# A change to a kernel

A Trainium2 kernel in Tile for eight cores. Each change is traced through the code before it is run; then its result is given, and at the end why.

## The inputs

From the reference program:

~~~python
D_MODEL = 1024
BATCH = 1
SEQ = 1024
DEPTH = 1
D_MIX = D_MODEL
RWKV_WIDTH = D_MIX // 2
RWKV_HEAD = 64
RWKV_HEADS = RWKV_WIDTH // RWKV_HEAD
GMLP_WIDTH = D_MIX - RWKV_WIDTH
GMLP_GROUPS = 8
GMLP_GROUP_DIM = GMLP_WIDTH // GMLP_GROUPS
CHUNK = 128
DECAY_LORA = 64
AAA_LORA = 64
GATE_LORA = 128
D_FF = 2816
RMS_EPS = 1e-6
GN_EPS = 64e-5
LN_EPS = 1e-5
FFN_RES_SCALE = 0.5
D_SHIFT = 3 * RWKV_WIDTH + DECAY_LORA + AAA_LORA + GATE_LORA
D_IN = D_SHIFT + 2 * GMLP_WIDTH
kernel_name = "hymba_rwkv7_gmlp_macaron"
_first_inputs = setup_float32
_narrow_inputs = setup_float32
~~~

The reference program's inputs, by name, type and shape, before any split over the cores:

~~~text
x: bfloat16 [1, 1024, 1024]
ffn1_norm: bfloat16 [1, 1024]
ffn1_w1: bfloat16 [1, 1024, 2816]
ffn1_w3: bfloat16 [1, 1024, 2816]
ffn1_w2: bfloat16 [1, 2816, 1024]
mix_norm: bfloat16 [1, 1024]
w_in: bfloat16 [1, 1024, 2816]
mu_shift: bfloat16 [1, 1792]
w0: bfloat16 [1, 512]
w_lora_up: bfloat16 [1, 64, 512]
a0: bfloat16 [1, 512]
a_lora_up: bfloat16 [1, 64, 512]
g_lora_up: bfloat16 [1, 128, 512]
k_k: bfloat16 [1, 512]
k_a: bfloat16 [1, 512]
r_k: bfloat16 [1, 8, 64]
gn_w: bfloat16 [1, 512]
gn_b: bfloat16 [1, 512]
sgu_ln_g: bfloat16 [1, 512]
sgu_ln_b: bfloat16 [1, 512]
sgu_w: bfloat16 [1, 8, 128, 128]
sgu_b: bfloat16 [1, 8, 128]
w_out: bfloat16 [1, 1024, 1024]
ffn2_norm: bfloat16 [1, 1024]
ffn2_w1: bfloat16 [1, 1024, 2816]
ffn2_w3: bfloat16 [1, 1024, 2816]
ffn2_w2: bfloat16 [1, 2816, 1024]
final_norm: bfloat16 [1024]
~~~

## The kernel

This version passes the check below. Parts that the changes do not touch are left out, as marked.

~~~python
from concourse import mybir
import concourse.bass as bass
import concourse.tile as tile
from concourse.replica_groups import get_cc_xor_peer_info
BF = mybir.dt.bfloat16
F32 = mybir.dt.float32
U16 = mybir.dt.uint16
ACT = mybir.ActivationFunctionType
ALU = mybir.AluOpType
AX = mybir.AxisListType.X
M8 = ("core_a", "core_b", "hbm")
GROUPS = [list(range(8))]
KAPPA = -0.6065306597126334
FT = ((0, 128), (128, 128), (256, 96))
def input_shard_spec():
    return {
        "ffn1_w1": (None, None, M8),
        "ffn1_w3": (None, None, M8),
        "ffn1_w2": (None, M8, None),
        "ffn2_w1": (None, None, M8),
        "ffn2_w3": (None, None, M8),
        "ffn2_w2": (None, M8, None),
        "w0": (None, M8),
        "w_lora_up": (None, None, M8),
        "a0": (None, M8),
        "a_lora_up": (None, None, M8),
        "g_lora_up": (None, None, M8),
        "k_k": (None, M8),
        "k_a": (None, M8),
        "r_k": (None, M8, None),
        "gn_w": (None, M8),
        "gn_b": (None, M8),
    }
def bc(ap, n):
    return ap.unsqueeze(1).broadcast_to([ap.shape[0], n, ap.shape[1]])
def bl(ap, n):
    return ap.unsqueeze(2).broadcast_to([ap.shape[0], ap.shape[1], n])
def kernel(tc, ins, outs):
# ... lines 39 to 45 stand in the diff
        ap = es.enter_context(tc.sbuf_pool(name="acts", bufs=1))
        pp = es.enter_context(tc.psum_pool(name="ps", bufs=8))
        def bank(dt=F32):
            return pp.tile([128, 512 if dt == F32 else 1024], dt, name="bank", tag="bank")
        SYNC = mybir.DependencyInfo(mybir.DependencyClass.Sync, mybir.DependencyReason.DATA)
        xin = ins["x"][0]
        n1c = cp.tile([128, 8], BF, name="n1c")
        with nc.allow_non_contiguous_dma(reason="small"):
            D.dma_start(out=n1c[:], in_=ins["ffn1_norm"][0].rearrange("(k p) -> p k", p=128))
        xrt = [ap.tile([128, 4, 1024], BF, name=f"xr{i}", tag=f"part{i}") for i in range(2)]
        xr = [xrt[i // 4][:, i % 4, :] for i in range(8)]
        for i in range(4):
            D.dma_start(out=xr[i], in_=xin[i * 128:(i + 1) * 128, :])
        def load_ffn(n, after=None):
            class Q:
                def dma_start(self, **k):
                    i = nc.sync.dma_start(**k)
                    if after is not None:
                        tc.add_manual_dep(i.ins, after, SYNC, reason="after the exchanges")
            D = Q()
            w1 = wp.tile([128, 8, 352], BF, name=f"w1_{n}", tag="w1")
            w3 = wp.tile([128, 8, 352], BF, name=f"w3_{n}", tag="w3")
            w2 = wp.tile([128, 3, 1024], BF, name=f"w2_{n}", tag="w2")
            s1 = ins[f"ffn{n}_w1"][0].rearrange("(k p) f -> p k f", p=128)
            s3 = ins[f"ffn{n}_w3"][0].rearrange("(k p) f -> p k f", p=128)
            cut = (0, 1, 2, 4, 6, 8) if n == 1 else (0, 8)
            for k0, k1 in zip(cut, cut[1:]):
                D.dma_start(out=w1[:, k0:k1, :], in_=s1[:, k0:k1, :])
                D.dma_start(out=w3[:, k0:k1, :], in_=s3[:, k0:k1, :])
            if n == 1:
                for i in range(4, 8):
                    D.dma_start(out=xr[i], in_=xin[i * 128:(i + 1) * 128, :])
            D.dma_start(out=w2[:, 0:2, :], in_=ins[f"ffn{n}_w2"][0][0:256, :].rearrange("(k p) f -> p k f", p=128))
            D.dma_start(out=w2[0:96, 2, :], in_=ins[f"ffn{n}_w2"][0][256:352, :])
            return w1, w3, w2
        f1 = load_ffn(1)
        xo = ap.tile([128, 1024], BF, name="xo")
        D.dma_start(out=xo[:], in_=xin[bass.ds(pid * 128, 128), :])
        winp = tc.sbuf_pool(name="winp", bufs=1)
# ... lines 85 to 87 left out
        gtmp = {(n, i): wpl.tile([128, 512], d, name=f"{n}{i}") for n, d in (("a1", F32), ("s1", BF), ("a3", BF)) for i in range(2)}
# ... lines 89 to 91 left out
        D.dma_start(out=mixg[:], in_=ins["mix_norm"][0:1, :].broadcast_to([128, 1024]))
        for a in range(0, 8, 2):
            D.dma_start(out=win[:, a:a + 2, :], in_=wsrc[:, a:a + 2, 0:1792])
        wba = wp.tile([128, 8, 672], BF, name="wba")
        hv = cp.tile([128, 10, 64], BF, name="hv")
        W0, A0, KK, KA, RK, GW, GB, MU = 0, 1, 2, 3, 4, 5, 6, 7
        for i, nm in enumerate(("w0", "a0", "k_k", "k_a", "r_k", "gn_w", "gn_b")):
            s = ins[nm][0] if nm == "r_k" else ins[nm]
            D.dma_start(out=hv[:, i, :], in_=s[0:1, :].broadcast_to([128, 64]))
        mus = ins["mu_shift"][0:1, 0:1536].rearrange("o (i h j) -> o i h j", i=3, h=8)
        for i in range(3):
            D.dma_start(out=hv[:, MU + i, :], in_=mus[:, i, bass.ds(pid, 1), :].rearrange("o h j -> o (h j)").broadcast_to([128, 64]))
        mul = cp.tile([128, 2], BF, name="mul")
        with nc.allow_non_contiguous_dma(reason="small"):
            D.dma_start(out=mul[:], in_=ins["mu_shift"][0, 1536:1792].rearrange("(k p) -> p k", p=128))
        wup = cp.tile([128, 128], BF, name="wup")
        G.memset(wup[:], 0.0)
        D.dma_start(out=wup[0:64, 0:64], in_=ins["w_lora_up"][0])
        D.dma_start(out=wup[64:128, 64:128], in_=ins["a_lora_up"][0])
        gup = cp.tile([128, 64], BF, name="gup")
        D.dma_start(out=gup[:], in_=ins["g_lora_up"][0])
        D.dma_start(out=wba[:], in_=wsrc[:, :, 1792:2464])
        wout = wp.tile([128, 8, 1024], BF, name="wout", tag="wout")
        n2g = cp.tile([128, 1024], BF, name="n2g")
        fng = cp.tile([128, 1024], BF, name="fng")
        def late_loads(after):
            for i in (D.dma_start(out=wout[:], in_=ins["w_out"][0].rearrange("(k p) f -> p k f", p=128)),
                      D.dma_start(out=n2g[:], in_=ins["ffn2_norm"][0:1, :].broadcast_to([128, 1024])),
                      D.dma_start(out=fng[:], in_=ins["final_norm"][:].unsqueeze(0).broadcast_to([128, 1024]))):
                tc.add_manual_dep(i.ins, after, SYNC, reason="after the exchanges")
        lng = cp.tile([128, 512], BF, name="lng")
        D.dma_start(out=lng[:], in_=ins["sgu_ln_g"][0:1, :].broadcast_to([128, 512]))
        lnb = cp.tile([128, 512], BF, name="lnb")
        D.dma_start(out=lnb[:], in_=ins["sgu_ln_b"][0:1, :].broadcast_to([128, 512]))
        wsg = ap.tile([128, 8, 128], BF, name="wsg")
        D.dma_start(out=wsg[:], in_=ins["sgu_w"][0].rearrange("g t s -> t g s"))
        sgb8 = cp.tile([8, 128], BF, name="sgb8")
        D.dma_start(out=sgb8[:], in_=ins["sgu_b"][0])
# ... lines 130 to 132 left out
        idn = cp.tile([128, 128], BF, name="idn")
        G.memset(idn[:], 0.0)
        sel(idn[:], [[-1, 128]], 1, 0, ALU.not_equal, 1.0)
        epsc = cp.tile([128, 4], F32, name="epsc")
        for i, e in enumerate((1e-6, 1e-5, 64e-5, 0.0)):
            V.memset(epsc[:, i:i + 1], e)
# ... lines 139 to 146 left out
        class Act:
            def _note(self, i):
                if acts["set"] is not None:
                    tc.add_manual_dep(i.ins, acts["set"], NOSYNC, reason="order")
                acts["prev"].append(i.ins.name)
                return i
            def activation(self, *a, **k):
                return self._note(nc.scalar.activation(*a, **k))
            def copy(self, *a, **k):
                return self._note(nc.scalar.copy(*a, **k))
            def mul(self, *a, **k):
                return self._note(nc.scalar.mul(*a, **k))
        S = Act()
        def act_set(name):
            p = nc.scalar.preload_act_table_set(name)
            for q in acts["prev"]:
                tc.add_manual_dep(p.ins, q, NOSYNC, reason="order")
            if not acts["prev"] and acts["set"] is not None:
                tc.add_manual_dep(p.ins, acts["set"], NOSYNC, reason="order")
            acts["prev"], acts["set"] = [], p.ins.name
        LNEXP, SILU, GELU = "natural_log_exp_and_others", "silu_and_others", "gelu_and_others"
        hT = [[ap.tile([128, 512], BF, name=f"hT{f}_{h}", tag=f"hT{f}_{h}") for h in range(2)] for f in range(3)]
        def up_wide(fw, rhs, th, mid=None):
            us = [(bank(), bank()) for _ in FT]
            for k in range(8):
                if mid is not None:
                    mid(k)
                for (fo, fn), u in zip(FT, us):
                    for w, o in ((fw[0], u[0]), (fw[1], u[1])):
                        T.matmul(o[0:fn, :], lhsT=w[:, k, fo:fo + fn], rhs=rhs(k, th), start=k == 0, stop=k == 7)
            return [(f, FT[f][1], th, us[f][0], us[f][1]) for f in range(3)]
        def up_one(fw, rhs, th, f):
            fo, fn = FT[f]
            u1, u3 = bank(), bank()
            for w, u in ((fw[0], u1), (fw[1], u3)):
                for k in range(8):
                    T.matmul(u[0:fn, :], lhsT=w[:, k, fo:fo + fn], rhs=rhs(k, th), start=k == 0, stop=k == 7)
            return f, fn, th, u1, u3
# ... lines 185 to 198 stand in the diff
                        for f, (fo, fn) in enumerate(FT):
                            T.matmul(ps[:, 0:cw], lhsT=hT[f][tt // 4][0:fn, (tt % 4) * 128:(tt % 4 + 1) * 128],
                                     rhs=w2[0:fn, f, co:co + cw], start=f == 0, stop=f == 2)
                        if tt % 2 == 0:
                            S.mul(part[q][:, tt, :], ps[:, 0:cw], 0.5)
                        else:
# ... lines 205 to 210 stand in the diff
            S.activation(rs[:], rs[:], ACT.Exp, scale=-0.5)
            return rs
        xT = [ap.tile([128, 8, 512], BF, name=f"xT{h}", tag=f"actT{h}") for h in range(2)]
        ones = cp.tile([128, 128], F32, name="ones")
        V.memset(ones[:], 1.0)
        def stage1(h, kss):
            for ks in kss:
                bs = {k2: bank(BF) for k2 in ks}
                for i in range(4):
                    for k2 in ks:
                        for kk in range(2):
                            T.transpose(bs[k2][:, kk * 512 + i * 128: kk * 512 + (i + 1) * 128], xr[h * 4 + i][:, (k2 * 2 + kk) * 128:(k2 * 2 + kk + 1) * 128], idn[:])
                for k2 in ks:
                    for kk in range(2):
                        V.tensor_scalar(xT[h][:, k2 * 2 + kk, :], bs[k2][:, kk * 512:(kk + 1) * 512], n1f[:, k2 * 2 + kk:k2 * 2 + kk + 1], None, ALU.mult)
        def stage1_sq(h):
            ss = ap.tile([128, 4], F32, name="ss", tag="ss", bufs=2)
            for i in range(4):
                jk = ap.tile([128, 1024], BF, name="junk", tag="junk", bufs=2)
                S.activation(jk[:], xr[h * 4 + i], ACT.Square, scale=1.0 / 32, accum_out=ss[:, i:i + 1])
            return rms_scale(ss[:], 4)
        def stage1b(h, rs):
            dg = dgt[0]
            for i in range(4):
                V.tensor_scalar(dg[:, i, :], idn[:], rs[:, i:i + 1], None, ALU.mult)
            b = bank()
            T.matmul(b[:], lhsT=ones[:], rhs=dg[:].rearrange("p a b -> p (a b)"), start=True, stop=True)
            V.tensor_copy(rsb[h][:], b[:])
        def gated1(f, fn, th, u1, u3):
            a1, s1, a3 = (gtmp[n, (f + th) % 2] for n in ("a1", "s1", "a3"))
            V.tensor_tensor(a1[0:fn, :], u1[0:fn, :], rsb[th][0:fn, :], ALU.mult)
            S.activation(s1[0:fn, :], a1[0:fn, :], ACT.Silu)
            V.tensor_tensor(a3[0:fn, :], u3[0:fn, :], rsb[th][0:fn, :], ALU.mult)
            V.tensor_tensor(hT[f][th][0:fn, :], a3[0:fn, :], s1[0:fn, :], ALU.mult)
        ET = mybir.EngineType
        r1 = lambda k, th: xT[th][:, k, :]
        with tc.manual_schedule(engines={ET.PE, ET.Activation, ET.DVE}):
            act_set(LNEXP)
            wz = bank()
            for i in range(7):
                T.matmul(wz[:], lhsT=zero[:, 0:128], rhs=zero[:], start=i == 0, stop=i == 6)
            stage1(0, ((0, 1, 2, 3),))
            s0 = stage1_sq(0)
            s1_ = stage1_sq(1)
            act_set(SILU)
            def mid(k):
                if k == 4:
                    stage1b(0, s0)
                if k == 5:
                    stage1(1, ((0, 1),))
                if k == 7:
                    stage1(1, ((2, 3),))
            us = up_wide(f1, r1, 0, mid)
            stage1b(1, s1_)
            pend = list(us)
            for f in range(3):
                gated1(*pend.pop(0))
                pend.append(up_one(f1, r1, 1, f))
            for u in pend:
# ... lines 270 to 276 stand in the diff
            cw = PIECES[q][1]
            rows = res + [recv[q][:, r, :] for r in range(8)]
            for i, rr_ in enumerate(rows):
                T.matmul(b[:, 0:cw], lhsT=idn[:], rhs=rr_, start=i == 0, stop=i == len(rows) - 1)
            return b
        def normed(src, pieces, gain, out, keep=None):
            ss = ap.tile([128, len(pieces)], F32, name="ss2", tag=f"ss2{len(pieces)}", bufs=2)
            xg = ap.tile([128, 1024], F32, name="xg", tag="xg")
            for q, (co, cw) in enumerate(pieces):
                jk = ap.tile([128, 1024], BF, name="junk", tag="junk", bufs=2)
                S.activation(jk[:, 0:cw], src[q], ACT.Square, scale=1.0 / 32, accum_out=ss[:, q:q + 1])
                V.tensor_tensor(xg[:, co:co + cw], src[q], gain[:, co:co + cw], ALU.mult)
            s1 = ap.tile([128, 1], F32, name="s1", tag="s1", bufs=2)
            V.tensor_reduce(s1[:], ss[:], AX, ALU.add)
            rs = rms_scale(s1[:], 1)
            if keep is not None:
                co, cw = pieces[-1]
                V.tensor_copy(keep[:, co:co + cw], src[-1])
            V.tensor_scalar(out[0], xg[:, 0:512], rs[:, 0:1], None, ALU.mult)
            S.activation(out[1], xg[:, 512:1024], ACT.Copy, scale=rs[:, 0:1])
            if keep is not None:
                for q, (co, cw) in enumerate(pieces[:-1]):
                    V.tensor_copy(keep[:, co:co + cw], src[q])
        def warm(n):
            b = bank()
            for i in range(n):
                T.matmul(b[:], lhsT=zero[:, 0:128], rhs=zero[:], start=i == 0, stop=i == n - 1)
        x1 = ap.tile([128, 1024], F32, name="x1", tag="x1")
        h2 = ap.tile([128, 1024], BF, name="h2", tag="h2")
        h2T = ap.tile([128, 8, 128], BF, name="h2T")
        def rms_late(get, pieces, gain, h, hT_, keep):
            n = len(pieces)
            ss = ap.tile([128, n], F32, name="ss2", tag=f"ss2{n}", bufs=2)
# ... lines 310 to 312 left out
            def gained(q):
                co, cw = pieces[q]
                V.tensor_tensor(h[:, co:co + cw], src[q], gain[:, co:co + cw], ALU.mult)
                jk = ap.tile([128, 1024], BF, name="junk", tag="junk", bufs=2)
                S.activation(jk[:, 0:cw], src[q], ACT.Square, scale=1.0 / 32, accum_out=ss[:, q:q + 1])
            def turned(q):
                co, cw = pieces[q]
                b = bank(BF)
                for k in range(co // 128, (co + cw) // 128):
                    T.transpose(b[:, k * 128 - co:(k + 1) * 128 - co], h[:, k * 128:(k + 1) * 128], idn[:])
                o, i = hT_[:, co // 128:(co + cw) // 128, :], b[:, 0:cw].rearrange("p (k t) -> p k t", t=128)
                V.tensor_copy(o, i) if q == last else S.copy(o, i)
# ... lines 325 to 331 left out
            s1 = ap.tile([128, 1], F32, name="s1", tag="s1", bufs=2)
            V.tensor_reduce(s1[:], ss[:], AX, ALU.add)
            rs = rms_scale(s1[:], 1)
            rp = ap.tile([128, 2], BF, name="rp", tag="rp", bufs=2)
            V.tensor_copy(rp[:, 0:1], rs[:])
            V.tensor_tensor(rp[:, 1:2], rs[:], rp[:, 0:1], ALU.subtract)
            def kept():
                for q, (co, cw) in enumerate(pieces):
                    V.tensor_copy(keep[:, co:co + cw], src[q])
            return rs, rp, kept
        with tc.manual_schedule(engines={ET.PE, ET.Activation, ET.DVE}):
            def x1b(q):
                co, cw = PIECES[q]
                return reduce_recv(q, [xo[:, co:co + cw]])[:, 0:cw]
            rs2, rp2, kept1 = rms_late(x1b, PIECES, mixg, h2, h2T, x1)
        def two_terms(x, name, after=None):
            hi = ap.tile([128, 1024], BF, name=f"{name}h", tag="xh")
            lo_ = ap.tile([128, 1024], BF, name=f"{name}l", tag="xl")
            i = G.tensor_copy(hi[:], x[:])
            if after is not None:
                tc.add_manual_dep(i.ins, after, SYNC, reason="after the exchanges")
            G.tensor_tensor(lo_[:], x[:], hi[:], ALU.subtract)
            return hi, lo_
# ... lines 355 to 367 left out
        G.tensor_tensor(l_in[:], c_in[:], half[:], ALU.subtract)
        l_ex = cp.tile([128, 128], BF, name="l_ex")
        G.tensor_tensor(l_ex[:], c_ex[:], half[:], ALU.subtract)
        hones = cp.tile([128, 2], BF, name="hones")
        G.tensor_copy(hones[:, 0:1], half[:, 0:1])
        G.tensor_tensor(hones[:, 1:2], onesr[:, 0:1], half[:, 0:1], ALU.subtract)
# ... lines 374 to 408 left out
        G.tensor_scalar(muc[:], muf[:], -1.0, 1.0, ALU.mult, ALU.add)
        for j in range(2):
            G.tensor_scalar(dmu[:, j, :], idn[:], muf[:, j:j + 1], None, ALU.mult)
            G.tensor_scalar(dmi[:, j, :], idn[:], muc[:, j:j + 1], None, ALU.mult)
        for i, mm_ in enumerate((muc, muf)):
            G.tensor_scalar(aup[64:128, i, :], wup[64:128, 64:128], mm_[64:128, 0:1], None, ALU.mult)
        wsT = cp.tile([128, 8, 128], BF, name="wsT")
        def spatial():
            wsb = bank(BF)
            for g in range(8):
                T.transpose(wsb[:, g * 128:(g + 1) * 128], wsg[:, g, :], idn[:])
            S.copy(wsT[:].rearrange("p g t -> p (g t)"), wsb[:])
# ... lines 421 to 424 left out
        def to_T(src, nk, name):
            dst = ap.tile([128, nk, 128], BF, name=name)
            h = nk // 2
            for e in range(2):
                b = bank(BF)
                for k in range(h):
                    T.transpose(b[:, k * 128:(k + 1) * 128], src[:, (e * h + k) * 128:(e * h + k + 1) * 128], idn[:])
                o, i = dst[:, e * h:(e + 1) * h, :], b[:, 0:h * 128].rearrange("p (k t) -> p k t", k=h)
                S.copy(o, i) if e else V.tensor_copy(o, i)
            return dst
        def proj(c0, b=None, k0=0, k1=8, gm=False):
            b = b if b is not None else bank()
            for k in range(k0, k1):
# ... lines 438 to 447 left out
        for z in (zall[0][:], zall[1][:, 0:4, :]):
            tc.add_manual_dep(G.memset(z.bitcast(F32), 0.0).ins, mark["cast"], SYNC, reason="after the sends")
        for i in range(4):
            G.tensor_copy(zall[1][:, 4 + i, :].rearrange("p (c t) -> p c t", c=4), bc(idn[:], 4))
# ... lines 452 to 466 left out
        def m4(m, b):
            return m[:].unsqueeze(1).broadcast_to([128, 4, 64 // b, b])
        class St:
            pass
        R = [St(), St()]
        for g in range(2):
            R[g].g, R[g].c0 = g, 4 * g
        r0, r1 = R
        A = St()
        def ex_bcast(cc, q, out, in_, **kw):
            inc = cc.remote_dma_broadcast_einops(out, in_, remote_sem=cc.sems[q], **kw)
            cc.wait_inc(cc.sems[q], inc, acquire=[out])
        def proj_ev(i, b, eng):
            if eng:
                S.activation(f3(prkv[:, i]), b[:], ACT.Copy, scale=rs2[:, 0:1])
            else:
                V.tensor_scalar(f3(prkv[:, i]), b[:], rs2[:, 0:1], None, ALU.mult)
        def gate_mm(g):
            R[g].gb = bank()
            T.matmul(R[g].gb[:], lhsT=dmi[:, 1, :], rhs=rl[1][:, 1 + g * 512:1 + (g + 1) * 512], start=True, stop=False)
            T.matmul(R[g].gb[:], lhsT=dmu[:, 1, :], rhs=rl[1][:, g * 512:(g + 1) * 512], start=False, stop=True)
        def gate_th(g):
            R[g].sg = t([128, 512], BF, "sg")
            S.activation(R[g].sg[:], R[g].gb[:], ACT.Tanh, scale=0.5)
        def gate_up():
            A.Lg = bank()
            T.matmul(A.Lg[:], lhsT=onesr[:], rhs=guph[:].unsqueeze(1).broadcast_to([128, 8, 64]), start=True, stop=False)
            for c in range(8):
                T.matmul(A.Lg[:, c * 64:(c + 1) * 64], lhsT=R[c // 4].sg[:, (c % 4) * 128:(c % 4 + 1) * 128], rhs=guph[:], start=False, stop=c == 7)
        def gate_out():
            A.gt = t8(BF, "gt")
            S.copy(f3(A.gt[:]), A.Lg[:])
            A.gw = t8(BF, "gw")
            G.tensor_tensor(A.gw[:], A.gt[:], hvb(GW), ALU.mult)
        def decay_lora(g):
# ... lines 502 to 504 left out
            R[g].thp = ap.tile([128, 512], BF, name="thp", tag=f"hT0_{g}")
            S.activation(R[g].thp[0:64, :], b[0:64, :], ACT.Tanh)
        def rate():
            b = bank()
            T.matmul(b[:], lhsT=onesr[64:65, :], rhs=hv[64:65, A0:A0 + 1, :].broadcast_to([1, 8, 64]), start=True, stop=False)
            for c in range(8):
                for i, o in enumerate((1, 0)):
                    T.matmul(b[:, c * 64:(c + 1) * 64], lhsT=rl[0][64:128, c * 128 + o:c * 128 + o + 128], rhs=aup[64:128, i, :], start=False, stop=c == 7 and i == 1)
            A.tha = ap.tile([128, 8, 64], F32, name="tha", tag="junk", bufs=2)
            S.activation(f3(A.tha[:]), b[:], ACT.Tanh, scale=0.5)
        def decay():
            b = bank()
            T.matmul(b[:], lhsT=onesr[0:1, :], rhs=hv[0:1, W0:W0 + 1, :].broadcast_to([1, 8, 64]), start=True, stop=False)
            for c in range(8):
                T.matmul(b[:, c * 64:(c + 1) * 64], lhsT=R[c // 4].thp[0:64, (c % 4) * 128:(c % 4 + 1) * 128], rhs=wup[0:64, 0:64], start=False, stop=c == 7)
            A.thw = ap.tile([128, 8, 64], F32, name="thw", tag="junk", bufs=2)
            S.activation(f3(A.thw[:]), b[:], ACT.Tanh, scale=0.5)
        def sig_w():
            A.sig = ap.tile([128, 8, 64], BF, name="sig", tag="hT2_0")
            V.tensor_scalar(A.sig[:], A.thw[:], 0.5, 0.5, ALU.mult, ALU.add)
        def neg_a():
            A.na = ap.tile([128, 8, 64], BF, name="na", tag="hT2_1")
            V.tensor_scalar(A.na[:], A.tha[:], -0.5, -0.5, ALU.mult, ALU.add)
# ... lines 528 to 530 left out
        def shift(i, eng=1):
            b = bank()
            T.matmul(b[:], lhsT=idn[:], rhs=f3(rr[:, i]), start=True, stop=False)
            T.matmul(b[:], lhsT=dsh[:], rhs=f3(A.pm[:, i]), start=False, stop=False)
            T.matmul(b[:, 64:512], lhsT=esh[:], rhs=f3(A.pm[:, i, 0:7, :]), start=False, stop=True)
            S.copy(f3(A.rkv[:, i]), b[:]) if eng else V.tensor_copy(f3(A.rkv[:, i]), b[:])
            A.x[i] = A.rkv[:, i]
        def t(shape, dt, name, bufs=2):
            return rw.tile(shape, dt, name=name, tag=name, bufs=bufs)
        def t8(dt, name):
            return t([128, 8, 64], dt, name, 1)
        def key_dir():
            V.tensor_tensor(A.nkk[:], A.x[1], hvb(KK), ALU.mult)
            S.activation(A.sq[:], A.nkk[:], ACT.Square)
        def key_sum():
            V.tensor_reduce(A.ss[:], A.sq[:], AX, ALU.add)
            V.tensor_scalar(A.ss[:], A.ss[:], 1e-24, None, ALU.max)
        def key_rs():
            S.activation(A.ss[:], A.ss[:], ACT.Ln, scale=float(2 ** 20))
            S.activation(A.ss[:], A.ss[:], ACT.Exp, scale=-0.5, bias=lnc[:, 0:1])
# ... lines 551 to 555 left out
        def exps():
            ep = ap.tile([128, 4, 8, 64], BF, name="ep", tag="xg")
            A.eR, A.eI, A.eA, A.nkn = (ep[:, i] for i in range(4))
            S.activation(f3(A.eR), A.Lr[:], ACT.Exp, scale=KAPPA)
            S.activation(f3(A.eI), A.Lr[:], ACT.Exp, scale=-KAPPA)
            S.activation(f3(A.eA), A.La[:], ACT.Exp, scale=KAPPA)
# ... lines 562 to 566 left out
        def exps2():
            A.eC = t8(BF, "eC")
            S.activation(f3(A.eC[:]), A.Lc[:], ACT.Exp, scale=KAPPA)
            S.activation(f3(emd[:]), A.em[0:64, 0:16], ACT.Exp, scale=KAPPA)
        def k2_t1():
            A.t1 = ap.tile([128, 8, 64], F32, name="t1", tag="gv")
            kb = ap.tile([128, 2, 8, 64], BF, name="kb", tag="h2")
            A.k2, A.b_ = kb[:, 0], kb[:, 1]
            V.scalar_tensor_tensor(A.t1[:], A.tha[:], -1.0, hvb(KA), ALU.add, ALU.mult)
        def k2_mul():
            V.scalar_tensor_tensor(A.k2, A.t1[:], 1.0, A.x[1], ALU.add, ALU.mult)
        def a_dir():
            V.tensor_tensor(A.nkn, A.nkk[:], bl(A.ss[:], 64), ALU.mult)
# ... lines 580 to 587 left out
        def pair_T(d):
# ... lines 589 to 591 left out
            for x, b, o in ((A.bt[:], b2, 0), (A.rhs[:, 0], b1, 0), (A.rt[:], b1, 1), (A.kt[:], b2, 1)):
                for q in range(2):
                    T.transpose(b[:, (q * 2 + o) * 128:(q * 2 + o + 1) * 128], x[:, d.c0 + 2 * q:d.c0 + 2 * q + 2, :], idn[:])
            S.copy(d.AR[:].rearrange("p q i t -> p (q i t)"), b1[:, 0:512])
            V.tensor_copy(d.BK[:].rearrange("p q i t -> p (q i t)"), b2[:, 0:512])
        def pair_M(d):
# ... lines 598 to 601 left out
            for e in range(2):
# ... lines 603 to 609 left out
                S.copy(MN1e[:, :, e, 0, :], m[:, 0:256].rearrange("p (c t) -> p c t", c=2))
                V.copy_predicated(left(d.Tm.rearrange("p (q e) t -> p q e t", e=2)[:, :, e, :], 1, 0), lev[1][:].unsqueeze(1).broadcast_to([128, 2, 64, 1]).bitcast(U16),
# ... lines 612 to 614 left out
        def pair_N(d, which, i, o, msk):
            out = []
            for e in range(2):
# ... lines 618 to 626 left out
                out.append((mm, ev))
            return out
        def u2_in(d):
# ... lines 630 to 632 left out
            S.copy(A.rhs[:, 1, d.c0:d.c0 + 4], v4(b[:, 0:256]))
        def pool_a():
# ... lines 635 to 641 left out
            G.tensor_tensor(A.dD[:], bc(idn[0:64, 0:64], 8), bl(emd[:, :, 1], 64), ALU.mult)
        def bonus():
            bs_ = t([128, 8], F32, "bns", 1)
            V.tensor_reduce(bs_[:], A.rk[:], AX, ALU.add)
            gb = t8(F32, "gb")
            G.tensor_tensor(gb[:], A.x[2], bl(bs_[:], 64), ALU.mult)
            G.tensor_tensor(gb[:], gb[:], hvb(GB), ALU.add)
# ... lines 649 to 653 left out
        def level(li, pe=(), dve=(), act=()):
            b = LV[li]
            dve = list(dve)
            yt, yb, zp = {}, {}, {}
            for d in R:
# ... lines 659 to 663 left out
            for d in R:
                if b < 64:
                    yt[d.g] = bank()
                    T.matmul(yt[d.g][:, 0:256], lhsT=idn[:], rhs=left(d.Tm, b, 0), start=True, stop=False)
                yb[d.g] = bank()
                if d.g == 1 and b < 64:
                    T.matmul(yb[1][:, 0:256], lhsT=idn[:], rhs=left(d.TT, b, 1), start=True, stop=False)
                V.tensor_tensor(left(zslot[li * 2 + d.g], b, 0), zp[d.g][:, 0:256].rearrange("p (c n b) -> p c n b", c=4, b=b), m4(lev[b], b), ALU.mult)
            if b < 64:
                for d in R:
# ... lines 674 to 676 left out
                    S.copy(left(d.Tm, b, 0), yt[d.g][:, 0:256].rearrange("p (c n b) -> p c n b", c=4, b=b))
            if dve:
                dve.pop(0)()
            for d in R:
# ... lines 681 to 685 left out
                if on_dve:
                    V.tensor_tensor(o, i, o, ALU.add)
                else:
                    S.copy(o, i)
# ... lines 690 to 693 left out
        def wu(d):
            d.WU = t([128, 4, 2, 64], BF, "WU")
            for h in range(2):
# ... lines 697 to 700 left out
                S.copy(o, i) if h else V.tensor_copy(o, i)
        def states_in(d):
# ... lines 703 to 713 left out
            V.tensor_tensor(d.PT[:], v4(b1[0:64, 0:256]), A.dD[:, d.c0:d.c0 + 4], ALU.add)
        def out_g(d):
            d.GT = t([64, 4, 128], BF, "GT")
            b2 = bank()
            for c in range(4):
                T.matmul(b2[0:64, c * 128:(c + 1) * 128], lhsT=d.WU[:, c, 0, :], rhs=d.MN1[:, c, 1, :], start=True, stop=False)
                T.matmul(b2[0:64, c * 128:(c + 1) * 128], lhsT=A.rt[:, d.c0 + c, :], rhs=idn[:], start=False, stop=True)
            S.copy(d.GT[:], b2[0:64, :].rearrange("p (c t) -> p c t", c=4))
# ... lines 722 to 728 left out
        X = {}
        def step(n):
            d, c = R[(n - 1) // 4], (n - 1) % 4
# ... lines 732 to 734 left out
            else:
                xb = bank()
                T.matmul(xb[0:64, 0:64], lhsT=d.PT[:, c, :], rhs=X[n - 1][:], start=True, stop=True)
                V.scalar_tensor_tensor(X[n][:], xb[0:64, 0:64], emd[:, n, 0:1], d.Q[:, c, :], ALU.mult, ALU.add)
        def out_mm(n):
            d, c = R[n // 4], n % 4
            T.matmul((d.yb if c < 3 else d.y3)[:, c * 64:(c + 1) * 64], lhsT=d.GT[:, c, :], rhs=X[n][:], start=False, stop=c == 3 or (d.g == 1 and c == 2))
        def gn_stats(d, q0, q1):
# ... lines 743 to 749 left out
            S.activation(d.grs[:, q0:q1], d.gmv[:, q0:q1, 1], ACT.Ln, bias=epsc[:, 2:3])
            S.activation(d.grs[:, q0:q1], d.grs[:, q0:q1], ACT.Exp, scale=-0.5)
        def gn_rest(d, q0, q1, E):
            a, b = d.c0 + q0, d.c0 + q1
            yc = d.yc[:, q0:q1]
            V.tensor_tensor(yc, v4(d.yb[:, 0:256])[:, q0:q1], bl(d.gmv[:, q0:q1, 0], 64), ALU.subtract)
            E.tensor_tensor(yc, yc, A.gw[:, a:b], ALU.mult)
            E.tensor_tensor(yc, yc, bl(d.grs[:, q0:q1], 64), ALU.mult)
            E.tensor_tensor(yall[:, a:b, :], yc, A.gb[:, a:b], ALU.add)
        def gn_sub(d, q):
            V.scalar_tensor_tensor(d.yc[:, q, :], (d.yb if q < 3 else d.y3)[:, q * 64:(q + 1) * 64], d.gmv[:, q, 0:1], A.gw[:, d.c0 + q], ALU.subtract, ALU.mult)
        def gn_add(d, q0, q1):
            for q in range(q0, q1):
                V.scalar_tensor_tensor(yall[:, d.c0 + q, :], d.yc[:, q, :], d.grs[:, q:q + 1], A.gb[:, d.c0 + q], ALU.mult, ALU.add)
# ... lines 764 to 769 left out
        A.ss = ap.tile([128, 8], F32, name="kss")
        with tc.collective(replica_groups=GROUPS, shared_outs=[rlv[0], rlv[1], rr[:, 0], rr[:, 1], rr[:, 2]], sems=5) as cc, \
                tc.manual_schedule(engines={ET.PE, ET.Activation, ET.DVE}):
# ... lines 773 to 777 left out
            def lora_ev(j, b):
                V.tensor_tensor(lor[:, j, :], b[:, 0:128], rsx[:], ALU.mult)
                ex_bcast(cc, j, rlv[j], lor[:, j, :], repeat="R p f -> S p R f")
            a2a = dict(rearrange="R p S f -> S p R f")
            act_set(GELU)
# ... lines 783 to 785 left out
            for i in range(2):
                T.matmul(rb[:, 0:128], lhsT=rp2[:, i:i + 1].broadcast_to([128, 128]), rhs=idn[:], start=i == 0, stop=i == 1)
# ... lines 788 to 792 left out
            ex_bcast(cc, 2, rr[:, 1], prkv[:, 1], **a2a)
# ... lines 794 to 800 left out
            ex_bcast(cc, 3, rr[:, 0], prkv[:, 0], **a2a)
# ... lines 802 to 806 left out
            act_set(LNEXP)
            lora_b = lora(1)
            winbox.__exit__(None, None, None)
            rw = es.enter_context(tc.sbuf_pool(name="rw", bufs=2, reuse_waits="tile"))
# ... lines 811 to 820 left out
            ex_bcast(cc, 4, rr[:, 2], prkv[:, 2], **a2a)
# ... lines 822 to 826 left out
            def pv(k0, k1):
                if k0 == 0:
                    bv["b"] = bank()
                for k in range(k0, k1):
# ... lines 831 to 843 left out
            act_set(GELU)
# ... lines 845 to 847 left out
            def ln_sq():
                V.tensor_scalar(lst[:, 1:2], lst[:, 0:1], -1.0 / 512, None, ALU.mult)
                ljk = ap.tile([128, 512], BF, name="ljk", tag="s2", bufs=2)
                S.activation(ljk[:], gv[:], ACT.Square, bias=lst[:, 1:2], accum_out=lst[:, 2:3])
            level(0, [], [], [lambda: S.activation(gu[:], bu[:], ACT.Gelu, scale=rs2[:, 0:1])])
            shift_pm(2)
            late_loads(A.mark)
            x1h, x1l = two_terms(x1, "x1", A.mark)
            level(1, [N2A[0][0]], [N2A[0][1]], [lambda: S.activation(gv[:], bv["b"][:], ACT.Gelu, scale=rs2[:, 0:1], accum_out=lst[:, 0:1])])
# ... lines 857 to 869 left out
            act_set(LNEXP)
            S.activation(lst[:, 3:4], lst[:, 2:3], ACT.Ln, scale=1.0 / 512, bias=epsc[:, 1:2])
            S.activation(lst[:, 3:4], lst[:, 3:4], ACT.Exp, scale=-0.5)
# ... lines 873 to 875 left out
            V.tensor_scalar(gv[:], gv[:], lst[:, 1:2], lst[:, 3:4], ALU.add, ALU.mult)
            G.tensor_tensor(gv[:], gv[:], lng[:], ALU.mult)
            vn = ap.tile([128, 512], BF, name="vn")
            G.tensor_tensor(vn[:], gv[:], lnb[:], ALU.add)
# ... lines 880 to 886 left out
            x2b = [bank(), bank()]
            fill = []
            for q, xx in enumerate((x1h, x1l)):
                for dh in range(2):
                    fill.append((x2b[dh][:], idn[:], xx[:, dh * 512:(dh + 1) * 512], q == 0))
            def filler(n):
                for _ in range(n):
                    o, l, r, st = fill.pop(0)
# ... lines 895 to 916 left out
            yg = ap.tile([128, 512], BF, name="yg")
            out_in(r1)
            out_mm(4)
            out_mm(5)
            out_mm(6)
            step(7)
            V.tensor_tensor(yg[:, 0:256], b[:, 0:256], gu[:, 0:256], ALU.mult)
            out_mm(7)
            gn_stats(r1, 0, 3)
            gn_stats(r1, 3, 4)
            V.tensor_tensor(yg[:, 256:512], b[:, 256:512], gu[:, 256:512], ALU.mult)
            for q in range(4):
                gn_sub(r1, q)
            ygT = ap.tile([128, 4, 128], BF, name="ygT")
            for e in range(2):
                bt_ = bank(BF)
                for k in range(2):
                    T.transpose(bt_[:, k * 128:(k + 1) * 128], yg[:, (e * 2 + k) * 128:(e * 2 + k + 1) * 128], idn[:])
                S.copy(ygT[:, e * 2:e * 2 + 2, :], bt_[:, 0:256].rearrange("p (k t) -> p k t", k=2))
                filler(2)
            gn_add(r1, 0, 4)
            for dh in range(2):
                for k in range(4):
                    fill.append((x2b[dh][:], ygT[:, k, :], wout[:, 4 + k, dh * 512:(dh + 1) * 512], False))
            filler(8)
        yr = ap.tile([128, 8, 64], BF, name="yr")
# ... lines 943 to 1003 stand in the diff
~~~

## The check

Each version is built for the chip and then run in the instruction-level simulator with its race detector on. The run must end, and the outputs must be finite and agree with the reference within bounds. A version can fail by a data race, a semaphore race, a deadlock, NaN or inf, wrong values, a read of memory that it has not written, or a refusal by the build. The simulator fills memory that was never written with NaN and refuses most reads of bytes that still belong to an earlier tile. Tile gives a tile its slot at its first write; tiles of one tag take their slots in the order in which the code first writes them, while other ready work may be reordered; a deadlock over slots is found when the kernel is built.

## Change 1, to the kernel above

~~~diff
--- before.py
+++ after.py
@@ -39,7 +39,7 @@
     nc = tc.nc
     V, S, G, T, D = nc.vector, nc.scalar, nc.gpsimd, nc.tensor, nc.sync
     pid = D.partition_id()
-    from contextlib import ExitStack
+    from contextlib import ExitStack, contextmanager
     with ExitStack() as es:
         cp = es.enter_context(tc.sbuf_pool(name="const", bufs=1))
         wp = es.enter_context(tc.sbuf_pool(name="wts", bufs=1))
@@ -185,14 +185,15 @@
         PIECES = ((0, 512), (512, 256), (768, 256))
         recv = []
         mark = {}
-        def ffn_down_rs(w2):
+        @contextmanager
+        def ffn_down_rs(w2, more=(), nmore=0):
             def views(nm):
                 t0 = ap.tile([128, 8, 512], BF, name=f"{nm}0", tag={"rc": "actT0", "pt": "part0"}[nm])
                 t1 = ap.tile([128, 2, 8, 256], BF, name=f"{nm}1", tag={"rc": "actT1", "pt": "part1"}[nm])
                 return [t0[:], t1[:, 0], t1[:, 1]]
             recv[:] = views("rc")
             part = views("pt")
-            with tc.collective(replica_groups=GROUPS, shared_outs=recv, sems=3) as cc:
+            with tc.collective(replica_groups=GROUPS, shared_outs=recv + list(more), sems=3 + nmore) as cc:
                 for q, (co, cw) in enumerate(PIECES):
                     for tt in range(8):
                         ps = bank()
@@ -205,6 +206,7 @@
                             mark["cast"] = V.tensor_scalar(part[q][:, tt, :], ps[:, 0:cw], 0.5, None, ALU.mult).ins.name
                     inc = cc.remote_dma_broadcast_einops(recv[q], part[q], remote_sem=cc.sems[q], rearrange="R p S f -> S p R f")
                     cc.wait_inc(cc.sems[q], inc, acquire=[recv[q]])
+                yield cc
         def rms_scale(ss, n):
             rs = ap.tile([128, n], F32, name="rs", tag=f"rs{n}", bufs=2)
             S.activation(rs[:], ss, ACT.Ln, bias=epsc[:, 0:1])
@@ -270,7 +272,8 @@
                 gated1(*u)
         wbb = wp.tile([128, 8, 352], BF, name="wbb", tag="w1")
         D.dma_start(out=wbb[:], in_=wsrc[:, :, 2464:2816])
-        ffn_down_rs(f1[2])
+        with ffn_down_rs(f1[2]):
+            pass
         act_set(LNEXP)
         def reduce_recv(q, res):
             b = bank()
@@ -943,61 +946,115 @@
         with tc.collective(replica_groups=GROUPS, shared_outs=[yr[:]], sems=1) as cc:
             inc = cc.remote_dma_broadcast_einops(yr[:], yall[:], remote_sem=cc.sems[0], rearrange="R p S f -> S p R f")
             cc.wait_inc(cc.sems[0], inc, acquire=[yr[:]])
-        with tc.manual_schedule(engines={ET.PE, ET.Activation, ET.DVE}):
-            warm(4)
-            yrT = to_T(yr[:].rearrange("p h j -> p (h j)"), 4, "yrT")
-            for dh in range(2):
-                for k in range(4):
-                    T.matmul(x2b[dh][:], lhsT=yrT[:, k, :], rhs=wout[:, k, dh * 512:(dh + 1) * 512], start=False, stop=k == 3)
-            x2 = ap.tile([128, 1024], F32, name="x2", tag="x1")
-            h3 = ap.tile([128, 1024], BF, name="h3", tag="h2")
-            H2 = ((0, 512), (512, 512))
-            normed([x2b[0][:], x2b[1][:]], H2, n2g, [h3[:, 0:512], h3[:, 512:1024]], x2)
-            warm(5)
-            h3T = to_T(h3, 8, "h3T")
-            warm(5)
-        x2h, x2l = two_terms(x2, "x2")
-        act_set(SILU)
+        act_set(LNEXP)
         hat = [ap.tile([128, 2, 8, 256], BF, name=f"ha{i}", tag=f"actT{i}") for i in range(2)]
         ha = [hat[i // 2][:, i % 2] for i in range(4)]
-        with tc.collective(replica_groups=GROUPS, shared_outs=ha, sems=4) as cc:
-            for i in range(4):
-                inc = cc.remote_dma_broadcast_einops(ha[i], h3T[:, i * 2:(i + 1) * 2, :].rearrange("p k t -> p (k t)"), remote_sem=cc.sems[i], repeat="R p f -> S p R f")
-                cc.wait_inc(cc.sems[i], inc, acquire=[ha[i]])
-        def gated2(f, fn, th, u1, u3):
-            a1 = ap.tile([128, 512], BF, name="s2", tag="s2", bufs=2)
-            S.activation(a1[0:fn, :], u1[0:fn, :], ACT.Silu)
-            V.tensor_tensor(hT[f][th][0:fn, :], u3[0:fn, :], a1[0:fn, :], ALU.mult)
+        rsa = ap.tile([128, 8, 2], BF, name="rsa")
+        x2 = ap.tile([128, 1024], F32, name="x2", tag="x1")
+        h3 = ap.tile([128, 1024], BF, name="h3", tag="h2")
+        h3T = ap.tile([128, 8, 128], BF, name="h3T")
+        rp3 = ap.tile([128, 2], BF, name="rp3")
+        with tc.collective(replica_groups=GROUPS, shared_outs=ha + [rsa[:]], sems=5) as cc, \
+                tc.manual_schedule(engines={ET.PE, ET.Activation, ET.DVE}):
+            yrT = to_T(yr[:].rearrange("p h j -> p (h j)"), 4, "yrT")
+            ss = ap.tile([128, 2], F32, name="ss3")
+            def out_half(dh, k0, k1):
+                for k in range(k0, k1):
+                    T.matmul(x2b[dh][:], lhsT=yrT[:, k, :], rhs=wout[:, k, dh * 512:(dh + 1) * 512], start=False, stop=k == 3)
+            def gain3(i):
+                V.tensor_tensor(h3[:, i * 256:(i + 1) * 256], x2b[i // 2][:, (i % 2) * 256:(i % 2 + 1) * 256], n2g[:, i * 256:(i + 1) * 256], ALU.mult)
+            def turn3(i):
+                b = bank(BF)
+                for k in range(2):
+                    T.transpose(b[:, k * 128:(k + 1) * 128], h3[:, (i * 2 + k) * 128:(i * 2 + k + 1) * 128], idn[:])
+                S.copy(h3T[:, i * 2:i * 2 + 2, :], b[:, 0:256].rearrange("p (k t) -> p k t", k=2))
+                ex_bcast(cc, i, ha[i], h3T[:, i * 2:(i + 1) * 2, :].rearrange("p k t -> p (k t)"), repeat="R p f -> S p R f")
+            def sq3(dh):
+                jk = ap.tile([128, 1024], BF, name="junk", tag="junk", bufs=2)
+                S.activation(jk[:, 0:512], x2b[dh][:], ACT.Square, scale=1.0 / 32, accum_out=ss[:, dh:dh + 1])
+            out_half(0, 0, 4)
+            gain3(0)
+            gain3(1)
+            out_half(1, 0, 2)
+            turn3(0)
+            out_half(1, 2, 4)
+            turn3(1)
+            gain3(2)
+            gain3(3)
+            sq3(0)
+            turn3(2)
+            turn3(3)
+            sq3(1)
+            s1 = ap.tile([128, 1], F32, name="s1", tag="s1", bufs=2)
+            V.tensor_copy(x2[:, 0:512], x2b[0][:])
+            V.tensor_reduce(s1[:], ss[:], AX, ALU.add)
+            rs3 = rms_scale(s1[:], 1)
+            V.tensor_copy(rp3[:, 0:1], rs3[:])
+            V.tensor_tensor(rp3[:, 1:2], rs3[:], rp3[:, 0:1], ALU.subtract)
+            ex_bcast(cc, 4, rsa[:], rp3[:], repeat="R p f -> S p R f")
+            act_set(SILU)
+            V.tensor_copy(x2[:, 512:1024], x2b[1][:])
+            warm(10)
+        x2h, x2l = two_terms(x2, "x2")
         f2 = load_ffn(2, A.mark)
-        obt = wp.tile([128, 2, 8, 512], BF, name="oa", tag="wout")
-        for i in range(2):
-            G.memset(obt[:, i].bitcast(F32), 0.0)
+        obt = wp.tile([128, 8, 1024], BF, name="oa", tag="wout")
+        oss = ap.tile([128, 8, 2], BF, name="oss")
+        G.memset(obt[:].bitcast(F32), 0.0)
+        G.memset(oss[:], 0.0)
         r2 = lambda k, th: ha[k // 2][:, th * 4:(th + 1) * 4, (k % 2) * 128:(k % 2 + 1) * 128]
         hT = [[ap.tile([128, 512], BF, name=f"hT{f}_{h}", tag=f"hT{f}_{h}") for h in range(2)] for f in range(3)]
-        for u in up_wide(f2, r2, 0):
-            gated2(*u)
-        for f in range(3):
-            gated2(*up_one(f2, r2, 1, f))
-        ffn_down_rs(f2[2])
-        act_set(LNEXP)
-        x3p = [reduce_recv(q, [x2h[:, co:co + cw], x2l[:, co:co + cw]])[:, 0:cw] for q, (co, cw) in enumerate(PIECES)]
+        rsb2 = ap.tile([128, 2, 512], F32, name="rsb2", tag="xg")
+        def scales(th):
+            b = bank()
+            for r in range(4):
+                for i in range(2):
+                    T.matmul(b[:, r * 128:(r + 1) * 128], lhsT=rsa[:, th * 4 + r, i:i + 1].broadcast_to([128, 128]), rhs=idn[:], start=r == 0 and i == 0, stop=r == 3 and i == 1)
+            V.tensor_copy(rsb2[:, th, :], b[:])
+        def gated2(f, fn, th, u1, u3):
+            a1 = ap.tile([128, 512], F32, name="a2", tag="junk", bufs=2)
+            m = ap.tile([128, 512], BF, name="s2", tag="s2", bufs=2)
+            V.tensor_tensor(a1[0:fn, :], u1[0:fn, :], rsb2[0:fn, th, :], ALU.mult)
+            S.activation(a1[0:fn, :], a1[0:fn, :], ACT.Silu)
+            V.tensor_tensor(m[0:fn, :], a1[0:fn, :], rsb2[0:fn, th, :], ALU.mult)
+            V.tensor_tensor(hT[f][th][0:fn, :], u3[0:fn, :], m[0:fn, :], ALU.mult)
+        def mid2(k):
+            if k == 7:
+                scales(0)
+                scales(1)
+        with tc.manual_schedule(engines={ET.PE, ET.Activation, ET.DVE}):
+            pend = up_wide(f2, r2, 0, mid2)
+            for f in range(3):
+                gated2(*pend.pop(0))
+                pend.append(up_one(f2, r2, 1, f))
+            for u in pend:
+                gated2(*u)
         of = ap.tile([128, 1024], BF, name="of")
-        normed(x3p, PIECES, fng, [of[:, 0:512], of[:, 512:1024]])
-        NO = 4
-        wo = 1024 // NO
-        oa = [obt[:].rearrange("p a b c -> p (a b c)")[:, i * 8 * wo:(i + 1) * 8 * wo].rearrange("p (r f) -> p r f", r=8) for i in range(NO)]
-        with tc.collective(replica_groups=GROUPS, shared_outs=oa, sems=NO) as cc:
+        s1 = ap.tile([128, 1], F32, name="s1f")
+        ss = ap.tile([128, 3], F32, name="ssf")
+        with ffn_down_rs(f2[2], [obt[:], oss[:]], 4) as cc:
+            act_set(LNEXP)
+            for q, (co, cw) in enumerate(PIECES):
+                b = reduce_recv(q, [x2h[:, co:co + cw], x2l[:, co:co + cw]])
+                V.tensor_tensor(of[:, co:co + cw], b[:, 0:cw], fng[:, co:co + cw], ALU.mult)
+                jk = ap.tile([128, 1024], BF, name="junk", tag="junk", bufs=2)
+                S.activation(jk[:, 0:cw], b[:, 0:cw], ACT.Square, scale=1.0 / 32, accum_out=ss[:, q:q + 1])
+            V.tensor_reduce(s1[:], ss[:], AX, ALU.add)
+            sends = [(obt[:, :, co:co + cw], of[:, co:co + cw]) for co, cw in PIECES] + [(oss[:], s1[:].bitcast(BF))]
             for arm in tc.SwitchCoreId([ET.Pool], n=128):
                 me = arm.logical % 8
                 to = get_cc_xor_peer_info(arm.logical, me, node_id_4=arm.node_id_4)
-                for i in range(NO):
-                    cc.remote_dma(oa[i][:, me, :], of[:, i * wo:(i + 1) * wo], remote_sem=cc.sems[i], pid=to.peer_pid, routing_id=to.peer_routing_id, dma_engine_mask=to.peer_dma_mask)
+                for i, (o, x_) in enumerate(sends):
+                    cc.remote_dma(o[:, me, :], x_, remote_sem=cc.sems[3 + i], pid=to.peer_pid, routing_id=to.peer_routing_id, dma_engine_mask=to.peer_dma_mask)
                 if me == 0:
-                    for i in range(NO):
+                    for i, (o, x_) in enumerate(sends):
                         inc = sum(bin(get_cc_xor_peer_info(arm.logical + r, r, node_id_4=arm.node_id_4).peer_dma_mask).count("1") for r in range(8))
-                        cc.wait_inc(cc.sems[i], inc, acquire=[oa[i]])
+                        cc.wait_inc(cc.sems[3 + i], inc, acquire=[o])
                 else:
                     cc.wait_entry_barrier(synchronizes=[])
-        ov = outs[0][0].rearrange("(r p) d -> p r d", p=128)
-        for i in range(NO):
-            D.dma_start(out=ov[:, :, i * wo:(i + 1) * wo], in_=oa[i])
+        rs8 = ap.tile([128, 8], F32, name="rs8")
+        S.activation(rs8[:], oss[:].bitcast(F32).rearrange("p r o -> p (r o)"), ACT.Ln, bias=epsc[:, 0:1])
+        S.activation(rs8[:], rs8[:], ACT.Exp, scale=-0.5)
+        ov = outs[0][0].rearrange("(r p) d -> r p d", p=128)
+        for r in range(8):
+            V.tensor_scalar(obt[:, r, :], obt[:, r, :], rs8[:, r:r + 1], None, ALU.mult)
+            D.dma_start(out=ov[r], in_=obt[:, r, :])
~~~

### Trace

**Step 1. The hunks in order.**
- Import: `contextmanager` is added.
- `ffn_down_rs` becomes a generator context. It takes `more` and `nmore`, enlarges `shared_outs` and `sems`, and yields `cc` with the collective still open.
- First call: `with ffn_down_rs(f1[2]): pass`.
- Tail, x2 part: the `normed` call goes. `h3` is sent unnormalised in four pieces, and `rp3` (2 columns) is broadcast into `rsa`. This uses sems 0..4 and tags x1, h2, junk, actT0/1.
- Tail, FFN2: `scales` fills `rsb2` (tag xg), and `gated2` applies the scale (tags junk, s2).
- Tail, output: `of` is sent unnormalised with the square sum `s1`, on sems 3..6 of the FFN collective. `obt` becomes [128,8,1024], `oss` is new, and the final scaling runs after the gather.

**Step 2. The generator.** Does the first call change order? With `more=()` the list is `recv + []` and `sems=3+0`. The body is `pass`, so the collective exits right after the loop as before. `recv[:] = views("rc")` runs on entry, before any `reduce_recv`. Nothing differs in the first FFN.

**Step 3. Out projection.** `yrT` comes from `yr`, acquired by the preceding collective. `out_half(0,0,4)` runs k=0..3 with `start=False`, stop at k=3. `out_half(1,0,2)` runs k=0,1 without stop, and `out_half(1,2,4)` runs k=2,3 with stop. `gain3(0)` and `gain3(1)` read `x2b[0]` columns 0:256 and 256:512 after its k=3. `gain3(2)` and `gain3(3)` read `x2b[1]` and are written after `out_half(1,2,4)`. All eight products land before their reader.

Do ACT and VectorE collide on `x2b[0]`? The Trainium skill (PSUM) makes a same-bank access by two engines a collision. `sq3(0)` and the copy into `x2[:, 0:512]` touch the same bank tile, and Tile serialises same-bank pairs of two engines within one tensor.

**Step 4. Sends of h3T.** `turn3(i)` transposes two 128-column blocks into columns 0:256 of a BF bank, copies them to `h3T[:, 2i:2i+2, :]`, and sends them to `ha[i]`, [128,8,256]. For i=0 and i=3 the slices are 0:2 and 6:8. The fifth send is `rp3` [128,2] into `rsa` [128,8,2]. Indices 0..4 match `sems=5`, and each semaphore has one `wait_inc`. `rp3` has both columns written first: high part, then `rs3` minus it.

**Step 5. Activation sets.** Ln and Exp in `rms_scale` follow `act_set(LNEXP)`, and `act_set(SILU)` comes after them. Silu runs in `gated2`. The next `act_set(LNEXP)` stands inside the yielded block, after the `S.mul` calls, which are noted in `acts["prev"]`. The last Ln and Exp run under it. Every function has its set.

**Step 6. PSUM slots in FFN2.** `up_wide` first writes six banks at k=0. At k=7 `mid2` writes two more, one per `scales` call, making eight. Are the others free? The two `x2b` banks end with the `V.tensor_copy` calls into `x2`, earlier in the code. The `warm(10)` bank has only PE writers. The `scales` banks are released by `V.tensor_copy(rsb2...)`, which depends on PE work already issued. `up_one` f=0 takes those two, and f=1 takes the pair released by `gated2` on f=0. No PE instruction awaits a later VectorE one that needs PE, so no cycle forms.

**Step 7. The scale matrix.** `lhsT=rsa[:, th*4+r, i:i+1].broadcast_to([128,128])` against `idn` gives out[m,n] = rsa[n]. Only r=0,i=0 has `start`. By the Trainium skill on PSUM this clears the bits of the whole bank, so r=1,i=0 overwrites columns 128:256 and i=1 adds. At r=3,i=1 the group stops. Columns follow token blocks th*4..th*4+3, the same order as `r2`. In `gated2`, a1 = u1·rs, Silu in place, m = silu·rs, h = u3·m. That equals silu(u1·rs)·(u3·rs).

**Step 8. Shared tags.** `a2` is 512×4 = 2048 bytes and `junk` is 1024×2 = 2048. `rsb2` is 2×512×4 = 4096, the same as `ep`. `obt` is 16384 bytes, as `wout` is. Its first write, the memset, waits for the `out_half` readers of `wout`. New standalone tiles are tens of bytes each, so the growth is small.

**Step 9. The enlarged collective.** `recv` sits in actT0/1 after `ha`, whose readers are the up-projection matmuls. `obt[:]` and `oss[:]` are listed in `shared_outs` and zeroed earlier, so the local memsets are among the accesses that entry covers. Semaphores: q=0..2 for the pieces and 3..6 for the final sends, with `sems=3+4=7`. No index is used twice.

Can a final send wait on something that waits on it? It needs `of` or `s1`, which need `recv`, acquired on sems 0..2 from sends that do not need `obt`. Core 0's arm sends all four before its waits. There is no cycle in the printed lines. In the other arms `wait_entry_barrier(synchronizes=[])` now follows broadcast waits in the same `cc`. The Trainium skill does not say how that call treats a barrier already met, so this stays a residual risk.

**Step 10. Final shapes.** The sends are `obt[:, :, co:co+cw][:, me, :]`, [128,cw], from `of[:, co:co+cw]`. The pieces 512+256+256 cover 1024. `s1` [128,1] fp32 viewed as BF is [128,2], matching `oss[:, me, :]`. Core 0 acquires each `o`, and together these cover `obt` and `oss` entirely. Each acquired `o` of `obt` is a strided part of the one listed `obt[:]`, where formerly the lists matched. The printed lines show no rule against it.

**Step 11. Final scale.** `oss` as fp32 is [128,8,1], rearranged to [128,8]. Square with scale 1/32 sums to the mean over 1024. Ln with 1e-6 and Exp at -0.5 give the rms factor. On the other cores `oss` is zero from the memset, so Ln sees 1e-6, finite, and `obt` zeros stay zero. The in-place `V.tensor_scalar` reads and writes the same elements with a per-partition fp32 scalar. Each `ov[r]` DMA follows its row's write as a tracked dependency. Could a remote write land after the scale? On core 0 the waits cover all eight senders per semaphore, and peers aim only at core 0.

**Step 12. Names and precision.** `ss` is rebound only after `sq3` has run, and `s1f` and `ssf` are fresh tiles. `of` is rounded before scaling rather than after, so one further BF rounding occurs at the end, which is small. `x2` is fully written before `two_terms`.

**Step 13. Weighing.** No fault was followed to a failure. The riskiest new access is the in-place scaling of `obt` on core 0 while peers write it remotely. It is closed by `cc.wait_inc(cc.sems[3 + i], inc, acquire=[o])` over all four sends. What remains is builder behaviour: strided acquires of one shared output, and the barrier wait in the merged collective. The version is expected to pass.

Verdict before the run: it passes the check (chance of passing: 72 in 100).

### Result

The version produced NaN or inf.

~~~text
concourse.bass_interp.WorkerFailure: Worker process crashed during simulation: 4 (exit code 1)
Worker 4 raised bass_rust.NonfiniteError: s1f_1917 has 1 nan elements, 0.390625%
~~~

## Trying a fix

The message names `s1f_1917` on worker 4: one NaN in 0.390625% of its elements, which is 1 in 256. `s1f` is [128,1] F32, 128 elements; only the sends line reads it as 256, through `s1[:].bitcast(BF)`. An fp32 word cut in two leaves its low 16 mantissa bits as a bf16, and those bits are arbitrary. When bits 14 to 7 are all ones and a lower bit is set, that half reads as NaN although the sum is finite. The last entry of `sends`, added by the change, sets this off. The payload has to be finite in the dtype in which it is sent. A rounded part and a remainder, as `rp3` carries, supply this and keep the dtype, shape and byte count of the send; the receiver must then add the two columns. No other printed send reinterprets fp32 bits.

~~~diff
--- before.py
+++ after.py
@@ -1040,5 +1040,8 @@
                 S.activation(jk[:, 0:cw], b[:, 0:cw], ACT.Square, scale=1.0 / 32, accum_out=ss[:, q:q + 1])
             V.tensor_reduce(s1[:], ss[:], AX, ALU.add)
-            sends = [(obt[:, :, co:co + cw], of[:, co:co + cw]) for co, cw in PIECES] + [(oss[:], s1[:].bitcast(BF))]
+            s1p = ap.tile([128, 2], BF, name="s1p")
+            V.tensor_copy(s1p[:, 0:1], s1[:])
+            V.tensor_tensor(s1p[:, 1:2], s1[:], s1p[:, 0:1], ALU.subtract)
+            sends = [(obt[:, :, co:co + cw], of[:, co:co + cw]) for co, cw in PIECES] + [(oss[:], s1p[:])]
             for arm in tc.SwitchCoreId([ET.Pool], n=128):
                 me = arm.logical % 8
@@ -1053,5 +1056,6 @@
                     cc.wait_entry_barrier(synchronizes=[])
         rs8 = ap.tile([128, 8], F32, name="rs8")
-        S.activation(rs8[:], oss[:].bitcast(F32).rearrange("p r o -> p (r o)"), ACT.Ln, bias=epsc[:, 0:1])
+        V.tensor_tensor(rs8[:], oss[:, :, 0], oss[:, :, 1], ALU.add)
+        S.activation(rs8[:], rs8[:], ACT.Ln, bias=epsc[:, 0:1])
         S.activation(rs8[:], rs8[:], ACT.Exp, scale=-0.5)
         ov = outs[0][0].rearrange("(r p) d -> r p d", p=128)
~~~

Both columns of `s1p` are ordinary finite bf16 values, so the send no longer carries raw mantissa bits. Their fp32 sum restores the mean square to about 16 bits, ample beside the bf16 output. On cores other than 0 the zeros still give 1e-6 inside Ln. The new tile takes a few bytes. The main risk is a fault hidden behind this one: `wait_entry_barrier` in the merged collective, or the strided acquires of `obt`. Chance of passing: 85 in 100.

The patched version passed the check.

The run confirms that the final send passes once `s1p` carries two bf16 columns; the patched version was not run on a chip. The sums are finite, since a NaN in `s1` would also stand in `s1p`. The patch only quiets the check: the same statistic still reaches the Ln. It gives up the exact fp32 value for about 16 bits and adds three VectorE instructions. The two hunks ran only together.

## Why change 1 failed

The rule comes from the message and the number format: the check judges values in the dtype of the view. A high half cannot offend while the fp32 value is finite, because it holds the same eight exponent bits. Before the change `normed` scaled `of` on its own core and BF data alone was sent there. Only the simulator's check objects: for a chip, both sides of the copy are BF, so no cast is needed, and Ln reads the bytes back as F32 (not run).

The trace in hindsight. Step 10 went wrong. It wrote "`s1` [128,1] fp32 viewed as BF is [128,2], matching `oss[:, me, :]`", and checked only the shape, not what value the low half has as a bf16. Apart from the Ln's own view of `oss`, the printed F32 views are memsets of 0.0, whose bits are finite in either dtype, and the U16 view of a mask is read as integers, so none of them vouches for this one.

Step 11 followed `oss` to the Ln only as fp32 and never as the BF tile in which it arrives. Step 13 was wrong that only builder behaviour remained: the run's own test for non-finite values had not been applied to the new BF view.

Step 9 gives weight to core 0 sending "all four before its waits". `wait_inc` by default executes nothing, so here it holds no send; the acquired buffers' later accesses wait for the count. Its worry over `wait_entry_barrier` did not show: the patched version keeps that line and passes.

To carry over. Where a change views fp32 data as bf16 to move it, ask what each half-word means in the narrow float dtype: the low mantissa bits can spell a NaN or an infinity that a finiteness check will report, even when the bytes are right.
